# A change to a kernel

A Trainium2 kernel in raw Bass. Each change is traced through the code before it is run; then its result is given, and at the end why.

## The inputs

From the reference program:

~~~python
D_MODEL = 1024
BATCH = 1
SEQ = 512
DEPTH = 2
CHUNK = 64
N_META = 16
Q_BLOCK = 128
EPS = 1e-5
N_A_LAYERS = DEPTH // 2
N_B_LAYERS = DEPTH - N_A_LAYERS
DIFF_HEAD_DIM = 64
DIFF_HEADS = D_MODEL // (2 * DIFF_HEAD_DIM)
DIFF_V_DIM = 2 * DIFF_HEAD_DIM
ROPE_THETA = 500000.0
ROT_DIM = DIFF_HEAD_DIM // 4
MLA_HEADS = D_MODEL // 64
MLA_NOPE = 64
MLA_ROPE = 32
MLA_V = 64
Q_LORA = 3 * D_MODEL // 8
KV_LORA = D_MODEL // 4
MLA_ROPE_THETA = 10000.0
D_FF = 128 * ((8 * D_MODEL // 3 + 127) // 128)
CONV_W = 3
DEPTH_2 = 1
CONV_WIDTH = D_MODEL
CONV_K = 3
HEAD_DIM = 64
N_Q_HEADS = 8
N_KV_HEADS = 2
GQA_GROUP = N_Q_HEADS // N_KV_HEADS
WINDOW = 128
BLOCK = WINDOW
ROPE_THETA_2 = 10000.0
Q_WIDTH = N_Q_HEADS * HEAD_DIM
KV_WIDTH = N_KV_HEADS * HEAD_DIM
D_FF_2 = 2816
FFN_CONV_K = 3
IN_SIZES = (CONV_WIDTH, CONV_WIDTH, CONV_WIDTH, Q_WIDTH, KV_WIDTH, KV_WIDTH, D_MODEL, D_MODEL)
IN_WIDTH = sum(IN_SIZES)
IN_SPLITS = tuple(int(c) for c in np.cumsum(IN_SIZES)[:-1])
def setup_inputs(seed=0):
    out = dict(first_inputs(seed))
    for name, value in second_inputs(seed + 1).items():
        if name != "x":
            out[name + "_2"] = value
    return out
def setup_inputs(seed=0):
    import zlib
    import numpy as np
    out = dict(_drawn_inputs(seed))
    spreads = {}
    factors = {'kv_norm': 8.0,
     'kv_a_norm': 8.0,
     'b_attn_norm': 8.0,
     'b_q_a_norm': 8.0,
     'ffn_conv_b': 7.058,
     'norm_mix_w_2': 2.924,
     'b_attn_out_2': 44.136,
     'sinks_2': 43.346,
     'norm_ffn_w_2': 13.546,
     'ffn_conv_b_2': 18.775,
     'norm_final_w_2': 8.3,
     'b_in_2': 3.637}
    for name, (base, spread) in spreads.items():
        noise = np.random.default_rng([zlib.crc32(name.encode()), seed]).standard_normal(out[name].shape)
        drawn = base * np.exp(spread * noise) if base else spread * noise
        out[name] = __import__('jax').numpy.asarray(drawn.astype(out[name].dtype))
    for name, factor in factors.items():
        out[name] = (out[name] * factor).astype(out[name].dtype)
    return out
~~~

## The kernel

This version passes the check below. Parts that the changes do not touch are left out, as marked.

~~~python
from collections import namedtuple
from contextlib import ExitStack
import numpy as np
import concourse.bass as bass
from concourse import mybir
F32 = mybir.dt.float32
F32R = mybir.dt.float32r
I32 = mybir.dt.int32
ALU = mybir.AluOpType
ACT = mybir.ActivationFunctionType
AX = mybir.AxisListType
P = 128
# ... lines 13 to 83 left out
def down_phases():
    found, s = {}, 0
    for layer, (j, tl, T, g0) in enumerate(((J_F0, TL_F0, T1, G_F0), (J_F1, TL_F1, T2, G_F1), (J_F2, TL_F2, T2, G_F2))):
        if layer == 2:
            found["gates"] = Down(s, None, J_GT, TL_GT, T2, None, TILES_G // 2)
# ... lines 89 to 96 left out
DOWNS = down_phases()
C_A11, C_S1, C_S2, C_A12, C_S3, C_S4, C_A22 = range(7)
CHUNK = HW // 2
SUM_AT = {C_S3: 0, C_S4: 1}
SUM_BANK = {C_S1: 6, C_S2: 7}
RAW_AT = {C_A12: 0, C_A11: 1, C_A22: 2}
SUM_STEP = {C_S1: 2, C_S2: 3, C_S4: 3, C_S3: 4}
CHUNK_ORDER = [(0, C_A11), (0, C_S1), (0, C_A12), (0, C_S2), (1, C_A11), (0, C_S3), (0, C_S4)]
CHUNK_ORDER += [(p, c) for p in range(1, TILES_G // 2) for c in range(C_A22) if (p, c) not in CHUNK_ORDER]
def ring(j):
    return (j + 2 * sum(d.n // FAST_PAIRS for d in DOWNS.values() if d.j < j)) % 4
def chunk_slot(d, p, c):
    return (2 * ring(d.j) + 7 * p + c) % 8
def after_down(j):
    return j in [d.j + 2 * d.n for d in DOWNS.values()]
# ... lines 112 to 173 left out
def program(nc, x_t, stream, params, positions, out):
    tabs_dram = nc.inline_tensor(rotary_tables(), "rotary_tables").ap()
    consts_dram = nc.inline_tensor(shape_constants(), "shape_constants").ap()
    with ExitStack() as ctx:
# ... lines 178 to 534 left out
        def lo_at(d, p, c):
            if c == C_A22:
                return lo_ready, d.j + 2 * p + 2
            if c in (C_S1, C_S2):
                return chunk_lo_dve, 8 * d.s + 2 * p + c
            return chunk_lo, 16 * d.s + 4 * p + {C_A11: 1, C_A12: 2, C_S3: 3, C_S4: 4}[c]
# ... lines 541 to 600 left out
        def _(pool):
# ... lines 602 to 642 left out
            for d in DOWNS.values():
                lo_parts(begun, d.j)
                for c in (C_A11, C_A12, C_S3, C_S4):
                    lo_chunk(d, 0, c)
                lo_chunk(d, 1, C_A11), lo_chunk(d, 0, C_A22)
                for p in range(1, d.n):
                    for c in (C_A11, C_A12, C_S3, C_S4, C_A22)[p == 1:]:
# ... lines 650 to 661 left out
        def _(pe):
# ... lines 663 to 736 left out
            def form(d, c, q):
                H = d.T // 2
                if d.f is None and c in (C_S2, C_S3, C_A22):
                    n = (C_S2, C_S3, C_A22).index(c)
                    return gate_hi[:, q, n, :], gate_low(q)[:, n, :]
                if c in (C_S2, C_S3, C_A22):
                    n = (C_S2, C_S3, C_A22).index(c)
                    return form_hi[:, q, n, 0:H], form_lo[:, q, n, 0:H]
                k = 2 * q + (1 if c in (C_A12, C_S4) else 0)
                cols = slice(H, 2 * H) if c in (C_S1, C_S4) else slice(0, H)
# ... lines 747 to 749 left out
            def product(d, p, c, q0=0, q1=4):
                a, b, cc = pair_banks(p)
                bank = {C_A12: a, C_S1: b, C_S4: b}[c] if c in (C_A12, C_S1, C_S4) else cc
                if not q0:
                    pe.wait_ge(*lo_at(d, p, c))
                    if c == C_A11 and p > 1:
                        pe.wait_ge(tile_taken, d.tl + 2 * p - 2)
                    if c == C_S1:
                        pe.wait_ge(tile_taken, d.tl + (2 * p - 2 if p > 1 else p - 1))
                    if c == C_S2:
                        pe.wait_ge(u_copied, 8 * d.s + 2 * p + 1)
                    if c == C_S3:
                        pe.wait_ge(u_copied, 8 * d.s + 2 * p + 2)
                    if c == C_S4:
# ... lines 764 to 766 left out
                opens = c in (C_A11, C_S1, C_A12)
                out_ap, slot = ps[:, bank, 0:d.T // 2], chunk_slot(d, p, c)
                for q in range(q0, q1):
                    if p == 0:
                        if d.f is None and c in (C_S2, C_S3, C_A22):
                            pe.wait_ge(xf_ready, q + 1)
                        elif d.f is None:
                            pe.wait_ge(xs_ready, 2 * q + (2 if c in (C_A12, C_S4) else 1))
                        elif c in (C_S2, C_S3, C_A22):
                            pe.wait_ge(form_ready, 5 * d.f + q + (2 if c == C_A22 and q == 3 else 1))
                        else:
                            pe.wait_ge(g_ready, d.g0 + 2 * q + (2 if c in (C_A12, C_S4) else 1))
# ... lines 779 to 785 left out
            def down(d):
                product(d, 0, C_A11), product(d, 0, C_S1)
                product(d, 0, C_A12, 0, 3), product(d, 0, C_S2, 0, 3), product(d, 1, C_A11, 0, 2)
                product(d, 0, C_A12, 3), product(d, 0, C_S2, 3), product(d, 1, C_A11, 2)
                product(d, 0, C_S3), product(d, 0, C_S4), product(d, 0, C_A22)
# ... lines 791 to 793 left out
            def ffn(j, tl, x0, g0, T, norm, Tn=None, layer=0):
                Tn = Tn or T
                for n, g in enumerate(GROUPS):
# ... lines 797 to 799 left out
                    if (layer, n) in DOWNS:
                        down(DOWNS[layer, n])
# ... lines 802 to 1231 left out
            down(DOWNS["gates"])
# ... lines 1233 to 1240 left out
        def _(dve):
# ... lines 1242 to 1321 left out
            def weight_sum(d, p, c):
                j, b, steps = d.j + 2 * p, p % 2, 16 * d.s + 4 * p
                a11, a12, a21, a22 = [raw_chunk(d, p, n) for n in (1, 0, 3, 2)]
                s1, s2 = [ps[:, SUM_BANK[c], 0:CHUNK] for c in (C_S1, C_S2)]
                s3, s4 = sums_of(d)[:, b, 0, :], sums_of(d)[:, b, 1, :]
                if c == C_S1:
                    dve.wait_ge(*raw_loaded_at(j))
                    dve.wait_ge(*raw_loaded_at(j + 1))
                    wait(dve, chunk_lo_dve, 8 * d.s + 2 * p)
                    V.tensor_tensor(s1, a21, a22, ALU.subtract).then_inc(sum_step, 1)
                elif c == C_S2:
                    dve.wait_ge(sum_step, steps + 1)
                    V.tensor_tensor(s2, a11, s1, ALU.subtract).then_inc(sum_step, 1)
                elif c == C_S4:
                    wait(dve, chunk_lo, 16 * d.s + 4 * (p - 1))
                    dve.wait_ge(sum_step, steps + 2)
                    V.tensor_tensor(s4, a12, s2, ALU.subtract).then_inc(sum_step, 1)
                else:
                    V.tensor_tensor(s3, a21, a11, ALU.subtract).then_inc(sum_step, 1)
            def weight_sums(d, p):
                for c in (C_S1, C_S2, C_S4, C_S3):
                    weight_sum(d, p, c)
# ... lines 1344 to 1348 left out
            def products_taken(d, p):
# ... lines 1350 to 1353 left out
                if 0 < p < d.n - 1:
                    weight_sums(d, p + 1)
                dve.wait_ge(*used_at(d, p, C_S1))
                V.tensor_tensor(last, ps[:, b, 0:H], last, ALU.add).then_inc(post_step, 1)
                def seventh_added():
                    dve.wait_ge(*used_at(d, p, C_S3))
                    dve.wait_ge(*post_at(d, p, 1))
                    V.tensor_tensor(last, ps[:, cc, 0:H], last, ALU.add).then_inc(post_step, 1)
                if not p:
                    weight_sum(d, 1, C_S1), weight_sum(d, 1, C_S2)
                    seventh_added()
                    weight_sum(d, 1, C_S4), weight_sum(d, 1, C_S3)
                if p:
                    seventh_added()
                if p + 1 < d.n:
                    sum_low(d, p + 1, C_S1), sum_low(d, p + 1, C_S2)
                dve.wait_ge(u_copied, 8 * d.s + 2 * p + 2)
                V.tensor_tensor(upper, upper, sq[:, p % 2, 0:2 * H], ALU.add).then_inc(post_step, 1)
                dve.wait_ge(*used_at(d, p, C_S4))
# ... lines 1373 to 1486 left out
            def ffn(j, tl, layer, g0, T, norm, norm_next, gain=None, x0=0, Tn=None):
# ... lines 1488 to 1490 left out
                for n, g in enumerate(GROUPS):
                    d = DOWNS[layer, n] if (layer, n) in DOWNS else None
                    if d:
                        def early(m):
                            if m == g - 2:
                                weight_sum(d, 0, C_S1)
                        def between(m):
                            if m == g - 2:
                                weight_sum(d, 0, C_S2), weight_sum(d, 0, C_S4)
                            if m == g - 1:
                                sum_low(d, 0, C_S1), sum_low(d, 0, C_S2)
                        for m in range(g):
                            ffn_pair(j + 2 * m, tl + 2 * m, m, f + m, layer, g0 + m, T, Tn, 0, d,
                                     lambda: early(m), lambda: between(m))
                            if m == g - 2:
                                weight_sum(d, 0, C_S3)
# ... lines 1507 to 1913 left out
                        window_output(u)
                    if m == unit2_at(u) + 1:
                        window_scores(u)
                if m < TILES_C:
                    dve.wait_ge(half_done, J_C + m + 1)
                    wait(dve, y_ready, m - 1)
                    V.tensor_tensor(y_val[:, m % 2, :], result(J_C + m, T2), r_c, ALU.mult).then_inc(tile_taken, 1)
                for u in range(8):
                    if m == unit2_at(u) + 1:
                        window_probs(u)
                if 2 <= m < 2 + KD:
                    hm = h[:, m - 2, META:T1]
                    V.scalar_tensor_tensor(hm, hm, pcol("final_norm", m - 2), r[:, 0:T2], ALU.mult,
                                           ALU.mult).then_inc(h2_ready, 1)
                if m - 1 in (0, 2, 3, 4, 5):
                    rotate2(m - 1)
                jj, part = divmod(m - 1 - 6, 3)
                if 0 <= jj < KD and part:
                    mix(jj, part == 1)
            def gate_operands(q):
                values = y_val[:, 0:2, :]
                pair = slice(2 * q, 2 * q + 2)
                wait(dve, xs_ready, 2 * q)
                wait(dve, xf_ready, q)
                V.tensor_tensor(values, x_hi[:, pair, 0:T2].bitcast(F32), x_lo[:, pair, 0:T2].bitcast(F32),
                                ALU.add).then_inc(xs_step, 1)
                dve.wait_ge(xs_step, 5 * q + 1)
                left, right = slice(0, HT), slice(HT, T2)
                even, odd = y_val[:, 0, :], y_val[:, 1, :]
                V.tensor_tensor(even[:, left], even[:, left], r_c[:, left], ALU.mult).then_inc(xs_step, 1)
                V.tensor_tensor(gate_even, even[:, right], r_c[:, right], ALU.mult).then_inc(xs_step, 1)
                dve.wait_ge(xs_step, 5 * q + 3)
                V.tensor_tensor(even[:, right], gate_even, even[:, left], ALU.subtract).then_inc(xs_step, 1)
                V.tensor_tensor(odd, odd, r_c, ALU.mult).then_inc(xs_step, 1)
                dve.wait_ge(xs_step, 5 * q + 5)
                V.tensor_tensor(gate_temp[:, 0, :], odd[:, right], even[:, right], ALU.add).then_inc(xf_step, 1)
                V.tensor_tensor(gate_temp[:, 1, :], odd[:, right], gate_even, ALU.add).then_inc(xf_step, 1)
                dve.wait_ge(xf_step, 3 * q + 1)
                V.tensor_tensor(gate_temp[:, 2, :], odd[:, left], gate_temp[:, 0, :], ALU.subtract).then_inc(xf_step, 1)
                for e in range(2):
                    dve.wait_ge(xs_hi_done, 2 * q + e + 1)
                    V.tensor_tensor(x_lo[:, 2 * q + e, 0:T2], y_val[:, e, :], x_hi[:, 2 * q + e, 0:T2].bitcast(F32),
                                    ALU.subtract).then_inc(xs_ready, 1)
                dve.wait_ge(xf_hi_done, q + 1)
                V.tensor_tensor(gate_low(q), gate_temp, gate_hi[:, q, :, :].bitcast(F32),
                                ALU.subtract).then_inc(xf_ready, 1)
            def attention_operand(g):
                parts(o2[:, g, :], x_hi[:, 2 * g, 0:T2], x_lo[:, 2 * g, 0:T2], xh_done, X_AO + g, x_ready)
            def gates_taken(d, p):
                a, b, cc = pair_banks(p)
                last = gate_last[:, p % 2, :]
                if 0 < p < d.n - 1:
                    weight_sums(d, p + 1)
                dve.wait_ge(*used_at(d, p, C_S1))
                if p > 1:
                    dve.wait_ge(tile_taken, d.tl + 2 * p - 2)
                V.tensor_copy(last, ps[:, b, 0:HT]).then_inc(post_step, 1)
                def seventh_added():
                    dve.wait_ge(*used_at(d, p, C_S3))
                    dve.wait_ge(*post_at(d, p, 1))
                    V.tensor_tensor(last, ps[:, cc, 0:HT], last, ALU.add).then_inc(post_step, 1)
                if p == 0:
                    weight_sums(d, 1)
                if p == d.n - 1:
                    attention_operand(0), attention_operand(1)
                seventh_added()
                if p + 1 < d.n:
                    sum_low(d, p + 1, C_S1), sum_low(d, p + 1, C_S2)
                dve.wait_ge(u_copied, 8 * d.s + 2 * p + 2)
                dve.wait_ge(*used_at(d, p, C_S4))
                V.tensor_tensor(cut(y_val[:, p % 2, :], T1), ps[:, a:a + 2, 0:HT],
                                cut(sq[:, p % 2, 0:T2], T1), ALU.add).then_inc(post_step, 2)
                if 0 < p <= KD // 2:
                    pair = slice(2 * p - 2, 2 * p)
                    dve.wait_ge(tile_taken, d.tl + 2 * p)
                    V.tensor_tensor(mixed[:, pair, :], mixed[:, pair, :], gate_c[:, pair, 0:T2],
                                    ALU.mult).then_inc(mixed_step, 1)
                if p == d.n - 1:
                    attention_operand(2), attention_operand(3)
            dve.wait_ge(half_done, J_CO)
# ... lines 1994 to 2003 stand in the diff
            dve.wait_ge(mixed_step, KD // 2)
            dve.wait_ge(tile_taken, TL_AO)
            def merged_low(m):
                dve.wait_ge(gh_done, G_MX + m + 1)
                V.tensor_tensor(g_lo[:, m, 0:T2], merged[m % 2], g_hi[:, m, 0:T2].bitcast(F32),
                                ALU.subtract).then_inc(g_ready, 1)
            for m in range(KD):
                if m % 2:
                    dve.wait_ge(half_done, J_AO + m // 2 + 1)
                else:
                    dve.wait_ge(first_of_two_done, m // 2 + 1)
                V.scalar_tensor_tensor(y_val[:, m % 2, :], result(J_AO + m, T2), pcol("b_attn_out", m),
                                       gate(KD + m), ALU.add, ALU.mult).then_inc(tile_taken, 1)
                if m:
                    merged_low(m - 1)
                dve.wait_ge(tile_taken, TL_AO + m + 1)
                wait(dve, g_ready, G_MX + m - 1)
                V.tensor_tensor(merged[m % 2], y_val[:, m % 2, :], mixed[:, m, :], ALU.add).then_inc(merge_step, 1)
            merged_low(KD - 1)
            dve.wait_ge(h2_ready, KD)
            residual(J_MX, TL_MX, T2, N_F2, "norm_ffn2", X_F2)
            ffn(J_F2, TL_F2, 2, G_F2, T2, N_F2, N_FIN2)
        @block.scalar
        def _(act):
            A = nc.scalar
            act.dma_start(par[:, :], params).then_inc(par_loaded, 16)
            def log_exp_tables():
                A.preload_act_table_set("natural_log_exp_and_others")
            def hi_part(j, i=0, stride=4):
                if isinstance(j, int) and j >= HALVES:
                    return
                act.wait_ge(raw_loaded[j % 4], 16 * (j // 4 + 1) + 4 * stride * i)
                wait(act, half_done, j - 3 + stride * i)
                A.activation(w_hi[:, ring(j), :], w_raw[:, j % 4, :], ACT.Copy).then_inc(hi_ready, 1)
            def hi_after(d, m):
                j = d.j + 2 * d.n + m
                act.wait_ge(*raw_loaded_at(j))
                act.wait_ge(*free_at(d, 7 * d.n + 2 * m))
                act.wait_ge(*free_at(d, 7 * d.n + 2 * m + 1))
                A.activation(w_hi[:, ring(j), :], w_raw[:, j % 4, :], ACT.Copy).then_inc(hi_ready, 1)
            def hi_chunk(d, p, c):
                if c in SUM_STEP:
                    act.wait_ge(sum_step, 16 * d.s + 4 * p + SUM_STEP[c])
                else:
                    act.wait_ge(*raw_loaded_at(d.j + 2 * p + (1 if c == C_A22 else 0)))
                act.wait_ge(*free_at(d, 7 * p + c))
                A.activation(chunks_hi[:, chunk_slot(d, p, c), :], chunk_source(d, p, c), ACT.Copy
                             ).then_inc(*((hi_ready, 2) if c == C_A22 else (chunk_hi, 1)))
            def keep(d, p, n):
                act.wait_ge(*used_at(d, p, (C_A11, C_S2)[n]))
                if p > 1:
                    act.wait_ge(*post_at(d, p - 2, kept_step(p - 2)))
                A.activation(kept(d, p, n), ps[:, pair_banks(p)[2], 0:d.T // 2], ACT.Copy).then_inc(u_copied, 1)
            def down(d, hidden):
                hi_chunk(d, 1, C_A11), hi_chunk(d, 0, C_A22)
                keep(d, 0, 0)
                q, H, jj = FAST_PAIRS - 1, d.T // 2, 2 * FAST_PAIRS - 1
                act.wait_ge(hid_step, hidden)
                A.activation(g_hi[:, jj, 0:2 * H], hid[:, 0:2 * H], ACT.Copy).then_inc(gh_done, 1)
                x = forms[:, 0:3 * H].rearrange("p (n t) -> p n t", n=3)
                for n0, n1, count in ((0, 2, 2), (2, 3, 3)):
                    act.wait_ge(form_step, 12 * d.f + 3 * q + count)
                    A.activation(form_hi[:, q, n0:n1, 0:H], x[:, n0:n1, :], ACT.Copy).then_inc(form_hi_done, 1)
                keep(d, 0, 1), keep(d, 1, 0)
                for c in range(1, 7):
                    hi_chunk(d, 1, c)
                hi_chunk(d, 2, 0)
                for p in range(1, FAST_PAIRS - 1):
                    keep(d, p, 1)
                    for c in range(1, 7):
                        hi_chunk(d, p + 1, c)
                    if p + 2 < FAST_PAIRS:
                        hi_chunk(d, p + 2, 0)
                    keep(d, p + 1, 0)
                hi_after(d, 0)
                keep(d, FAST_PAIRS - 1, 1)
                hi_after(d, 1), hi_after(d, 2)
            def square(src, k, sq0, taken, steps, T, i=0):
                act.wait_ge(*taken)
                wait(act, *steps)
# ... lines 2084 to 2139 left out
            def ffn(j, tl, layer, T, norm, norm_next, Tn=None):
                f, pair0, Tn = 0, FF * layer, Tn or T
                for n, g in enumerate(GROUPS):
# ... lines 2143 to 2145 left out
                    d = DOWNS[layer, n] if (layer, n) in DOWNS else None
# ... lines 2147 to 2163 left out
                    if d:
                        hi_part(d.j - 1)
                        convolved(g - 2)
                        hi_chunk(d, 0, C_A11), hi_chunk(d, 0, C_S1)
                        hi_chunk(d, 0, C_S2), hi_chunk(d, 0, C_A12)
                        convolved(g - 1, 0, lambda: (hi_chunk(d, 0, C_S3), hi_chunk(d, 0, C_S4)))
                    j, tl, f = j + 2 * g, tl + 2 * g, f + g
                    if layer == 0 and n == len(GROUPS) - 1:
                        act.wait_ge(half_done, DOWNS[0, 1].j + KD)
                        act.dma_start(cos_t, tabs_dram[2]).then_inc(tab2_loaded, 16)
                        act.dma_start(sin_t, tabs_dram[3]).then_inc(tab2_loaded, 16)
                    if layer == 1 and n == len(GROUPS) - 1:
                        act.wait_ge(half_done, DOWNS[1, 1].j + KD)
# ... lines 2177 to 2418 left out
            for hd in range(HEADS_B):
                head_b(hd)
            act.wait_ge(o_taken_b, 5 * HEADS_B)
            act.dma_start(pos_i, positions).then_inc(pos_loaded, 16)
            residual(J_BO, TL_BO, T3, N_BO)
            ffn(J_F1, TL_F1, 1, T3, N_BO, N_FIN1, Tn=T2)
            for m in range(TILES_C):
                hi_part(J_C + m + 3)
                if m == 0:
                    inverse_rms(N_FIN1, D, T2, r)
                    inverse_rms(N_MIX, D, T2, r2, mean=mean2)
                for u in range(8):
                    if m == unit2_at(u) + 3:
                        act.wait_ge(t2_done, u + 1)
                        wait(act, pv2_done, u)
                        kb = 0 if u % 4 else 1
                        A.activation(pt2[:, kb:, :], ps[:, 6 + kb:8, :], ACT.Copy).then_inc(pt2_ready, 1)
                    if m == unit2_at(u) + 1:
                        k0 = 0 if u % 4 else P
                        act.wait_ge(max2_step, 4 * u + 4)
                        for i in range(4):
                            last = A.activation(prob2[:, i, k0:], prob2[:, i, k0:], ACT.Exp, bias=neg2[:, i:i + 1],
                                                accum_out=sum2[:, i:i + 1])
                        last.then_inc(exp2_done, 1)
                        A.activation(sink_exp, sink_arg, ACT.Exp).then_inc(sink_done, 1)
                if m == 4:
                    act.wait_ge(vt2_done, 1)
                    A.activation(v2, ps[:, 3, :].rearrange("p (b n) -> p b n", b=4), ACT.Copy).then_inc(v2_ready, 1)
                jj, part = divmod(m - 6, 3)
                if 0 <= jj < KD and part == 2:
                    act.wait_ge(mix_step, 4 * jj + 1)
                    act.wait_ge(pads_set, 1)
                    A.activation(mix_conv, mix_pad[:, 0:T2], ACT.Copy, scale=pcol("conv_mix", jj)
                                 ).then_inc(mix_start, 1)
                if m == 0:
                    dst = cc_val
                elif m == 1:
                    dst = vt2
                elif m < 6:
                    dst = q2[:, m - 2, :]
                else:
                    dst = (cc_val, cx_val, cb_val)[part]
                    if m == 6:
                        act.wait_ge(k2q2_ready, 1)
                    wait(act, mix_step, 4 * jj - 3 if part < 2 else 4 * jj)
                act.wait_ge(tile_taken, TL_C + m + 1)
                A.activation(dst, y_val[:, m % 2, :], ACT.Identity, bias=pcol("b_in", m)).then_inc(y_ready, 1)
            d = DOWNS["gates"]
            def take_mixed(m):
                act.wait_ge(half_done, J_CO + m + 1)
                A.activation(mixed[:, m, :], result(J_CO + m, T2), ACT.Copy).then_inc(tile_taken, 1)
            def gate_high(q):
                for e in range(2):
                    act.wait_ge(xs_step, 5 * q + e + 4)
                    A.activation(x_hi[:, 2 * q + e, 0:T2], y_val[:, e, :], ACT.Copy).then_inc(xs_hi_done, 1)
            def gate_form_high(q):
                act.wait_ge(xf_step, 3 * q + 3)
                A.activation(gate_hi[:, q, :, :], gate_temp, ACT.Copy).then_inc(xf_hi_done, 1)
            def sigmoid(n, cols, src):
                return A.activation(gate(n)[:, cols], src, ACT.Sigmoid, bias=pcol("b_in", TILES_C + n))
            def last_gate(p):
                act.wait_ge(*post_at(d, p, 2))
                sigmoid(2 * p + 1, slice(HT, T2), gate_last[:, p % 2, :])
            def upper_gate(p):
                act.wait_ge(*post_at(d, p, 4))
                sigmoid(2 * p, slice(0, T2), y_val[:, p % 2, :])
            def lower_gate(p):
                act.wait_ge(*used_at(d, p, C_A22))
                sigmoid(2 * p + 1, slice(0, HT), ps[:, pair_banks(p)[2], 0:HT]).then_inc(tile_taken, 2)
            A.preload_act_table_set("sigmoid_and_others")
            hi_part(J_CO + 3)
            take_mixed(0)
            hi_part(J_CO + 4)
            gate_high(0), gate_form_high(0)
            take_mixed(1)
            hi_part(J_CO + 5)
            take_mixed(2)
            hi_part(J_CO + 6)
            gate_high(1), gate_form_high(1)
            take_mixed(3)
# ... lines 2499 to 2508 stand in the diff
            take_mixed(7)
            hi_chunk(d, 1, C_A11), hi_chunk(d, 0, C_A22)
            act.wait_ge(xf_ready, 4)
            keep(d, 0, 0), keep(d, 0, 1)
            for p in range(d.n - 1):
                keep(d, p + 1, 0) if p == 0 else keep(d, p, 1)
                for c in range(1, C_A22):
                    hi_chunk(d, p + 1, c)
                last_gate(p)
                hi_chunk(d, p + 1, C_A22)
                upper_gate(p)
                if p + 2 < d.n:
                    hi_chunk(d, p + 2, C_A11)
                lower_gate(p)
                if p:
                    keep(d, p + 1, 0)
            p = d.n - 1
            hi_after(d, 0)
            keep(d, p, 1)
            hi_after(d, 1), hi_after(d, 2)
            last_gate(p), upper_gate(p), lower_gate(p)
            for m in range(KD):
                if m % 2 == 0:
                    hi_part(J_AO + m // 2 + 3)
                act.wait_ge(merge_step, m + 1)
                A.activation(g_hi[:, m, 0:T2], merged[m % 2], ACT.Copy).then_inc(gh_done, 1)
            log_exp_tables()
            residual(J_MX, TL_MX, T2, N_F2)
            ffn(J_F2, TL_F2, 2, T2, N_F2, N_FIN2)
            for m, ready, count in ((4, fin_ready, 10), (0, fin_pool, 4)):
                act.wait_ge(ready, count)
                act.dma_start(out[:, m:m + 2, HALVES_OF_T[1]], h[:, m:m + 2, token_half(1)]).then_inc(stored, 16)
def pack_half(*blocks):
    out = np.zeros((P, HW), np.float32)
    for n, b in enumerate(blocks):
        out[:b.shape[0], n * P:n * P + b.shape[1]] = b
    return out
def column_tiles(w, cols=None):
    rows = w.shape[0] // P
    return [pack_half(*(w[k * P:(k + 1) * P, c:c + P] for k in range(rows)))
            for c in (range(0, w.shape[1], P) if cols is None else cols)]
def ffn_halves(w_in, w_out, layer):
    halves, f0 = [], 0
    for n, g in enumerate(GROUPS):
        for f in range(f0, f0 + g):
            halves += column_tiles(w_in, (f * P, (FF + f) * P))
        rows = w_out[f0 * P:(f0 + g) * P]
        if (layer, n) in DOWNS:
            rows = rows.reshape(g // 2, 2, P, D)[:, ::-1].transpose(1, 0, 2, 3).reshape(g * P, D)
        halves += column_tiles(rows)
        f0 += g
    return halves
def head_order2():
    return [16 * (n // 32) + n % 16 + (32 if n % 32 >= 16 else 0) for n in range(64)]
def input_columns2():
    cb, cc, cx, q, k, v, gc, ga = 0, 1024, 2048, 3072, 3584, 3712, 3840, 4864
    perm = np.array(head_order2())
    cols = [np.concatenate([k + perm, k + 64 + perm])]
    cols.append(v + np.arange(P))
    cols += [np.concatenate([q + 64 * (2 * t) + perm, q + 64 * (2 * t + 1) + perm]) for t in range(4)]
    for t in range(KD):
        cols += [o + P * t + np.arange(P) for o in (cc, cx, cb)]
    cols += [o + P * t + np.arange(P) for o in (gc, ga) for t in range(KD)]
    return np.concatenate(cols)
def weight_stream(i):
    qkv = i["a_w_qkv"][0]
    halves = []
    for hd in range(HEADS_A):
        blocks = [qkv[k * P:(k + 1) * P, D * part + P * hd:D * part + P * hd + P]
                  for part in (1, 0, 2) for k in range(KD)]
        halves += [pack_half(*blocks[6 * n:6 * n + 6]) for n in range(4)]
    halves += column_tiles(i["a_w_o"][0])
    halves += ffn_halves(i["ffn_w_in"][0], i["ffn_w_out"][0], 0)
    dkv = i["kv_w_dkv"]
    rope_key = np.zeros((D, P), np.float32)
    rope_key[:, NOPE:QB] = dkv[:, KKV * P:]
    halves += column_tiles(dkv, range(0, KKV * P, P)) + column_tiles(rope_key) + column_tiles(i["b_w_dq"][0])
    ukv, uq = i["kv_w_ukv"], i["b_w_uq"][0]
    keys = ukv.reshape(KKV * P, HEADS_B, 2, NOPE)[:, :, 0]
    halves += list(np.ascontiguousarray(ukv.reshape(KKV, P, HEADS_B, 2, NOPE)[:, :, :, 1]).reshape(KKV, P, D))
    queries = uq.reshape(KQ * P, HEADS_B, QB)
# ... lines 2590 to 2647 left out
~~~

## The check

Each version is built for the chip and then run in the instruction-level simulator with its race detector on. The run must end, and the outputs must be finite and agree with the reference within bounds. A version can fail by a data race, a semaphore race, a deadlock, NaN or inf, wrong values, a read of memory that it has not written, or a refusal by the build. The simulator fills memory that was never written with NaN and refuses most reads of bytes that still belong to an earlier tile.

## Change 1, to the kernel above

~~~diff
--- before.py
+++ after.py
@@ -1994,10 +1994,12 @@
             dve.wait_ge(o2_taken, 8)
             dve.wait_ge(y_ready, TILES_C)
             dve.wait_ge(h2_ready, KD)
-            for q in range(4):
+            d = DOWNS["gates"]
+            for q in range(3):
                 gate_operands(q)
-            d = DOWNS["gates"]
-            weight_sums(d, 0)
+            weight_sum(d, 0, C_S1), weight_sum(d, 0, C_S2)
+            gate_operands(3)
+            weight_sum(d, 0, C_S4), weight_sum(d, 0, C_S3)
             sum_low(d, 0, C_S1), sum_low(d, 0, C_S2)
             for p in range(d.n):
                 gates_taken(d, p)
@@ -2499,10 +2501,9 @@
             hi_part(J_CO + 7)
             gate_high(2), gate_form_high(2)
             take_mixed(4)
-            hi_chunk(d, 0, C_A11)
+            hi_chunk(d, 0, C_A11), hi_chunk(d, 0, C_S1)
             take_mixed(5)
             gate_high(3), gate_form_high(3)
-            hi_chunk(d, 0, C_S1)
             hi_chunk(d, 0, C_S2), hi_chunk(d, 0, C_A12)
             take_mixed(6)
             hi_chunk(d, 0, C_S3), hi_chunk(d, 0, C_S4)
~~~

### Trace

1. Hunks in order.
   - DVE: `d` is bound earlier. `gate_operands(0..2)` run, then `weight_sum` C_S1 and C_S2 (PSUM banks 6 and 7, `sum_step`), then `gate_operands(3)`, then C_S4 and C_S3 (`sums_of(d)`), then the unchanged `sum_low` calls.
   - ACT: `hi_chunk(d, 0, C_S1)` moves from behind `gate_form_high(3)` to directly behind `hi_chunk(d, 0, C_A11)`, ahead of `take_mixed(5)`. It touches `chunks_hi`, bank 6 and `chunk_hi`.

2. Order of counts. `weight_sums` issued C_S1, C_S2, C_S4, C_S3, and the new code issues the same order. With base B = 16*d.s, `sum_step` becomes B+1 (S1), B+2 (S2), B+3 (S4) and B+4 (S3). The `chunk_hi` order on ACT is still A11, S1, S2, A12, S3, S4, so counted waits keep their meaning.

3. Can ACT and DVE wait on each other? ACT's moved chunk waits `sum_step` B+2.
   - DVE reaches S1 after `gate_operands(2)`, which needs `xs_hi_done` 6 and `xf_hi_done` 3. ACT gives both in `gate_high(2), gate_form_high(2)`, before `take_mixed(4)`.
   - S1 and S2 then raise B+1 and B+2 without needing anything later from ACT, apart from the raw loads examined next.
   - DVE's `gate_operands(3)` waits `xs_hi_done` 7 and 8 and `xf_hi_done` 4. ACT gives these after the moved chunk and `take_mixed(5)`.
   - ACT next waits B+3 for `hi_chunk(d, 0, C_S2)`. S4 needs only B+2 and an old `chunk_lo` value, so DVE gets there. There is no cycle in these waits.

4. Do the raw loads depend on something behind the new waits? S1 waits for halves d.j and d.j+1. Taking the gates to follow the eight CO halves, these are J_CO+8 and J_CO+9. With `w_raw[:, j % 4, :]` they reuse the slots of J_CO+4 and J_CO+5. ACT converts those in `hi_part(J_CO + 4)` and `hi_part(J_CO + 5)`, both before `gate_high(1)`. `hi_part(J_CO + 7)`, also earlier, waits `raw_loaded` for its own half and `half_done` J_CO+4. The stream loader and pool's `lo_parts` are left out. No printed ACT step after `hi_chunk(C_A11)` is required for either load.

5. Is the chunk slot free earlier? `chunk_slot` gives 2*ring for A11 and 2*ring+1 for S1. These are the two halves of one ring entry, so both replace half J_CO+4. `take_mixed(4)` has already waited `half_done` J_CO+5, so PE has finished with it. The printed `free_at` wait for index 1 remains in any case; its body is not shown.

6. PSUM banks 6 and 7: who used them before? Window attention reads `ps[:, 6 + kb:8, :]` on ACT. DVE waits `o2_taken` 8 and `y_ready` TILES_C before any gate operand, and that still stands ahead of S1. The old position was behind `take_mixed(5)` and the new one is only behind `take_mixed(3)`. Could PE's CO result lie in bank 6 or 7? The body of `result` is left out. The old sums already ran without waiting for `take_mixed(6)` or `take_mixed(7)`, so they could overlap CO outputs, and the FFN writes S1 in `early` beside its tile products. That makes separate result banks likely but does not prove it.

7. Are there new PSUM overlaps between DVE and ACT? ACT reads bank 6 after B+2, so S1's write and S2's read of bank 6 are complete. S4 reads bank 7 and ACT's moved chunk reads bank 6, which are different banks. ACT reads bank 7 only after B+3, when S4 is done. `gate_operands(3)` works on `y_val`, `x_lo`, `gate_temp` and `gate_even`. The allocations of the last two are left out, and if either lay in bank 6 or 7 it would now clobber s1 or s2. `sum_low` keeps its place and its `chunk_hi` order.

8. Same-engine data: S2 waits `sum_step` B+1 before reading s1, and S4 waits B+2 before reading s2. These semaphore waits are what the Trainium skill demands, since its Vector engine page says the DRAIN does not make a read-after-write safe. S3 reads only raw chunks covered by S1's two waits. Each sum takes at most one PSUM input.

9. y_val and `gate_temp` reuse: `gate_operands(3)` still waits `xs_ready` 6 and `xf_ready` 3, and its inner waits are intact. The pause before it only delays it. The name `d` is bound before its first use and `gate_operands` does not read it.

10. Weighing: the wait graph closes, counts and their order are preserved, and slots are free. The riskiest access is the earlier DVE write to banks 6 and 7. `dve.wait_ge(o2_taken, 8)` orders it behind window attention. The remaining doubt is the unseen bank map and aliases. The forecast is that the version passes.

Verdict before the run: it passes the check (chance of passing: 86 in 100).

### Result

The version passed the check. It also gave the right result on a Trainium2 chip.

## Why change 1 passed

A near version deadlocked:

~~~text
DeadlockException: Deadlock detected!
simulate(): machine quiescent with 22 timeline(s) still parked — deadlock:
  core 0 I-11852: parked on SemWait { wait: SyncWait { sync_type: semaphore, id: 211, ant_name: Some("xs_ready"), wait_mode: sem_ge_imm, wait_value: Some(7), wait_reg: None }, receive_overhead_ns: 29 }
  core 0 I-19164: parked on SemWait { wait: SyncWait { sync_type: semaphore, id: 210, ant_name: Some("xs_hi_done"), wait_mode: sem_ge_imm, wait_value: Some(7), wait_reg: None }, receive_overhead_ns: 7 }
[cut]
~~~

From that version to this one:

~~~diff
--- before.py
+++ after.py
@@ -2504,6 +2504,6 @@
             hi_chunk(d, 0, C_A11), hi_chunk(d, 0, C_S1)
             take_mixed(5)
+            gate_high(3), gate_form_high(3)
             hi_chunk(d, 0, C_S2), hi_chunk(d, 0, C_A12)
-            gate_high(3), gate_form_high(3)
             take_mixed(6)
             hi_chunk(d, 0, C_S3), hi_chunk(d, 0, C_S4)
~~~

It could most easily have broken on the ACT and DVE queues, which wait on each other. DVE now issues C_S1 and C_S2, then `gate_operands(3)`, and only then C_S4. With q = 3 that call waits `xs_hi_done` 7 and 8 and `xf_hi_done` 4. The C_S4 sum raises `sum_step` to 16*d.s+3, the count that ACT's `hi_chunk(d, 0, C_S2)` waits for through `SUM_STEP`.

The line that keeps it right is `gate_high(3), gate_form_high(3)` ahead of `hi_chunk(d, 0, C_S2), hi_chunk(d, 0, C_A12)`. The moved `hi_chunk(d, 0, C_S1)` needs only 16*d.s+2, which C_S2 gives before `gate_operands(3)`.

The near version had those two lines swapped. ACT then waits for +3 before it can raise `xs_hi_done` to 7, while DVE waits for 7 before it can raise +3. The message shows `xs_hi_done` parked at 7, which fits `dve.wait_ge(xs_hi_done, 2 * q + e + 1)` at q = 3, e = 0. The wait on `xs_ready` 7 is likely PE's product wait at q = 3, a consequence. ACT's own wait is not in the printed part of the message.

The rule comes from the code: each queue issues in order, so no wait may stand ahead of the increment that its partner needs first.

The trace in hindsight. Step 3 decided it: it put `gate_high(3), gate_form_high(3)` before the B+3 wait and found that C_S4 needs only B+2 and an old `chunk_lo` value. Recounted: 6 and 3 for `gate_operands(2)`; 7, 8 and 4 for `gate_operands(3)`; slots 2*ring and 2*ring+1.

Steps 4 to 7 rested partly on left-out lines: the loader, `lo_parts`, `free_at`, `result`, and where `gate_temp` and `gate_even` lie. The simulator pass shows no conflict there under its checks. The chip run shows right values, but not the absence of every race.

To carry over. When work that another engine's result gates is put between steps of a counted sequence, list both queues in issue order. Check that the other engine gives that result before its first wait on a count raised after the inserted work.
